# A change to a kernel

A Trainium2 kernel in raw Bass. Each change is traced through the code before it is run; then its result is given, and at the end why.

## The inputs

From the reference program:

~~~python
D_MODEL = 2048
BATCH = 1
SEQ = 256
DEPTH = 1
N_MEM = 256
D_MIX = 2 * D_MODEL
D_SSD = D_MIX // 2
D_SC = D_MIX - D_SSD
SSD_HEADDIM = 64
SSD_HEADS = D_SSD // SSD_HEADDIM
SSD_GROUPS = 4
SSD_STATE = 128
SSD_CONV = 4
SSD_CHUNK = 256
D_XBC = D_SSD + 2 * SSD_GROUPS * SSD_STATE
DT_MIN = 1e-3
DT_MAX = 1e-1
SC_CONV = 3
SC_GROUPS = 16
XA_HEADS = 4
XA_HEADDIM = 128
D_XA = XA_HEADS * XA_HEADDIM
D_FF = ((8 * D_MODEL + 3 * 256 - 1) // (3 * 256)) * 256
NORM_EPS = 1e-5
D_IN_PROJ = D_SSD + D_XBC + SSD_HEADS + 3 * D_SC
IN_SPLITS = [D_SSD,
             D_SSD + D_XBC,
             D_SSD + D_XBC + SSD_HEADS,
             D_SSD + D_XBC + SSD_HEADS + D_SC,
             D_SSD + D_XBC + SSD_HEADS + 2 * D_SC]
CHUNK = 64
Q_BLOCK = 128
HEAD_DIM = 64
N_HEADS_DIFF = D_MODEL // (4 * HEAD_DIM)
N_HEADS_SB = D_MODEL // (4 * HEAD_DIM)
N_HEADS_CH = D_MODEL // (4 * HEAD_DIM)
DIFF_WIDTH = N_HEADS_DIFF * 2 * HEAD_DIM
SB_WIDTH = N_HEADS_SB * HEAD_DIM
def setup_inputs(seed=0):
    out = dict(first_inputs(seed))
    for name, value in second_inputs(seed + 1).items():
        if name != "x":
            out[name + "_2"] = value
    return out
def setup_inputs(seed=0):
    import zlib
    import numpy as np
    out = dict(_drawn_inputs(seed))
    spreads = {}
    factors = {'d_skip': 6.176,
     'ssd_norm': 3.839,
     'sc_norm': 4.28,
     'mem_norm': 8.0,
     'norm_xa': 8.0,
     'norm_ffn': 4.111,
     'lambda_q2_2': 8.0,
     'lambda_k2_2': 7.822,
     'diff_subln_2': 2.747,
     'sb_norm_2': 2.841,
     'ch_norm_2': 2.889,
     'conv_b_2': 7.018,
     'lambda_q1_2': 64.0,
     'lambda_k1_2': 8.0,
     'ffn_norm_2': 3.43}
    for name, (base, spread) in spreads.items():
        noise = np.random.default_rng([zlib.crc32(name.encode()), seed]).standard_normal(out[name].shape)
        drawn = base * np.exp(spread * noise) if base else spread * noise
        out[name] = jnp.asarray(drawn.astype(out[name].dtype))
    for name, factor in factors.items():
        out[name] = (out[name] * factor).astype(out[name].dtype)
    return out
~~~

## The kernel

This version passes the check below. Parts that the changes do not touch are left out, as marked.

~~~python
from contextlib import ExitStack
import numpy as np
import concourse.bass as bass
from concourse import mybir
F32 = mybir.dt.float32
F32R = mybir.dt.float32r
ALU = mybir.AluOpType
ACT = mybir.ActivationFunctionType
AX = mybir.AxisListType.X
P = 128
T = 256
BLK = 128
# ... lines 13 to 27 left out
C1 = [("ident", 128), ("tri", 384), ("mneg", 128)]
# ... lines 29 to 31 left out
    out, at = {}, 0
# ... lines 33 to 53 left out
def gemm_tiles():
    out = []
    for j in range(8):
        out += [("su", j, "H", 0, 16, 2), ("sc", j, "H", 0, 16, 2), ("sb", j, "H", 0, 16, 2)]
# ... lines 58 to 115 left out
def tasks():
    out = [(0, "sqx", 0), (18, "norm", 0), (30, "cr", 0)]
    out += [(END[NUM["sb", j]] // 4, "sc", j) for j in range(8)]
# ... lines 119 to 151 left out
BANKS = {
    "norm": [("b", 0, 2, "norm_mean", 1, 1)],
    "mnorm": [("b", 0, 2, "mnorm_mean", 1, 1)],
    "sc": [("b", 6, 7, "sc_root", 1, 1)],
    "cb": [(f"b{g}", 6 + g, 7 + g, "cb_copy", 4, g + 1) for g in range(4)],
    "dt": [("t", 10, 11, "dt_v", 6, 4), ("n", 17, 18, "dt_v", 6, 6)],
    "xs": [("b", 6, 7, "xs_copy", 1, 1)],
# ... lines 159 to 161 left out
    "dfa": [("s0", 2, 4, "dif_exp", 2, 1), ("s1", 5, 7, "dif_exp", 2, 2), ("t", 12, 13, "dif_copy", 1, 1)],
    "dfb": [("o", 0, 5, "dif_y", 1, 1), ("n", 2, 3, "dif_root", 1, 1)],
    "stk": [("s0", 2, 3, "stk_q", 2, 1), ("s1", 2, 3, "stk_q", 2, 2), ("c0", 12, 13, "stk_z", 2, 1),
            ("c1", 12, 13, "stk_z", 2, 2), ("o", 19, 24, "stk_y", 1, 1), ("n", 21, 22, "stk_root", 1, 1)],
    "bnd": [("s0", 2, 4, "bnd_exp", 2, 1), ("s1", 2, 4, "bnd_exp", 2, 2), ("t0", 9, 10, "bnd_copy", 2, 1),
            ("t1", 9, 10, "bnd_copy", 2, 2), ("o", 12, 17, "bnd_y", 1, 1), ("n", 14, 15, "bnd_root", 1, 1)],
}
def bank_table():
    uses = []
    for at, kind, i in TASKS:
        for name, lo, hi, sem, per, nth in BANKS.get(kind, ()):
            if sem == "y_made":
                lo, hi, value = lo - i, hi - i, made("xo", i)
            else:
                value = per * i + nth
            uses.append((at + lo, at + hi, kind, i, name, sem, value))
    uses.sort(key=lambda u: u[0])
    until, last, out = [-1] * 4, [None] * 4, {}
    for lo, hi, kind, i, name, sem, value in uses:
        free = [b for b in range(4) if until[b] < lo]
        assert free, (kind, i, name, lo)
        b = min(free, key=lambda x: until[x])
        out[kind, i, name] = (b, last[b])
        until[b], last[b] = hi, (sem, value)
    return out
BANK = bank_table()
class Seq:
    def __init__(self, e, sems, own):
        self.e, self.sems, self.own = e, sems, own
        self.count, self.had = {}, {}
        self.at = (own, 0)
    def wait_ge(self, name, n):
        if n > self.had.get(name, 0):
            self.e.wait_ge(self.sems[name], n)
            self.had[name] = n
    def then_inc(self, ins, name=None, n=None):
        name = name or self.own
        n = n or self.count.get(name, 0) + 1
        ins.then_inc(self.sems[name], 1)
        self.count[name] = n
        self.at = (name, n)
class Side:
    def __init__(self, programs):
        self.programs, self.live = programs, []
    def step(self, t):
        for kind, i in TASKS_AT.get(t, ()):
            if kind in self.programs:
                self.live.append(self.programs[kind](i))
        for g in list(self.live):
            if next(g, self) is self:
                self.live.remove(g)
def idle(n):
    for _ in range(n):
        yield
SEMS = (
    "pe_own act_own dve_own pool_own raw0 raw1 raw2 raw3 x0 x1 x2 x3 x4 x5 x6 x7 c1 gains vec mem c2 rel rows hank out "
# ... lines 218 to 224 stand in the diff
    "dif_s dif_max dif_exp dif_w dif_turn dif_copy dif_pv dif_sq dif_n dif_root dif_y "
    "stk_s stk_q stk_ln stk_m stk_c stk_z stk_exp stk_a stk_pv stk_sq stk_n stk_root stk_y "
    "bnd_s bnd_max bnd_exp bnd_w bnd_turn bnd_copy bnd_pv bnd_sq bnd_n bnd_root bnd_y gain_x pool_x"
).split()
class Chip:
    def __init__(self, nc, ctx, d, out):
        def sb(name, shape, dt=F32):
            return ctx.enter_context(nc.sbuf_tensor(name, shape, dt))
        self.d, self.out = d, out
        self.raw = sb("raw", [P, NRAW, SUB])
        self.whi = sb("whi", [P, NW, SUB], F32R)
        self.wlo = sb("wlo", [P, NW, SUB], F32R)
# ... lines 237 to 243 stand in the diff
        self.misc = [PS[:, i, :] for i in range(4, 8)]
        self.sems = {n: ctx.enter_context(nc.semaphore(n)) for n in SEMS}
        g = 12288
        self.vec = AR[:, g:g + NVEC]
        self.c1 = AR[:, g + NVEC:g + NVEC + NC1]
        g += NVEC + NC1
        self.SM = SM = AR[:, g:g + 512]
        g += 512
        self.G = [AR[:, g + 512 * i:g + 512 * i + 512] for i in range(6)]
        self.M = [AR[:, 9728 + 512 * i:10240 + 512 * i] for i in range(5)]
        self.N0, self.N1 = AR[:, 10368:10880], AR[:, 10880:11264]
        self.R = [AR[:, 5120:5632], AR[:, 5632:6144]]
        self.RN, self.RSQ, self.RN2 = AR[:, 17096:17352], SM[:, 224:480], SM[:, 224:480]
        self.SUM, self.SQ = self.G[0], [self.G[1], self.G[2]]
        self.MSUM, self.MSQ, self.RMB = self.M[0], [self.M[1], self.M[2]], self.G[3][:, 0:T]
# ... lines 259 to 265 stand in the diff
        self.dtT, self.nacs, self.arow, self.adt = SM[:, 0:64], SM[:, 64:128], SM[:, 128:160], SM[:, 160:224]
        self.KT, self.VM, self.QT = self.Z[:, 0:1024], self.Z[:, 1024:2048], self.Z[:, 2048:3072]
        self.mcol, self.xstat = SM[:, 200:202], SM[:, 160:192]
        self.g12, self.ucol, self.ucol2 = SM[:, 480:496], SM[:, 496:498], SM[:, 498:500]
        self.cm, self.cu = SM[:, 500:502], SM[:, 502:504]
        self.c2 = AR[:, 9216:9216 + NC2]
        self.lam = SM[:, 0:16]
        self.inv, self.nlam, self.eps_a, self.gain_a = (self.lam[:, i:i + 1] for i in (7, 8, 9, 10))
        self.Q = {"a": AR[:, 0:2048], "b": AR[:, 6144:7168], "c": AR[:, 0:1024]}
        self.K = {"a": AR[:, 2048:4096], "b": AR[:, 7168:8192], "c": AR[:, 1024:2048]}
        self.V = {"a": AR[:, 4096:6144], "b": AR[:, 8192:9216], "c": AR[:, 2048:3072]}
        self.HK = AR[:, 3072:5120]
        self.rows = nc.dram_tensor("rel_rows", [8, 512], F32).ap()
        self.hank = bass.AP(tensor=self.rows.tensor, offset=0, ap=[[1, P], [512, 8], [1, 256]])
        G, M, N0, N1, R = self.G, self.M, self.N0, self.N1, self.R
        self.u = [G[3], G[4]]
        self.sc_v, self.sc_q = [M[0], M[1]], [M[2], M[3]]
        self.bc_q, self.xs_q = [M[0], M[1]], [M[2], M[3], M[4]]
        self.dt_t = [G[5], M[0], M[1]]
        self.ssd_e = [(G[3], G[4]), (G[5], M[0]), (M[1], M[2])]
        self.grp_q = [M[3], M[4]]
        self.xa_p = [G[4], G[5], M[3], M[4]]
        self.f_q, self.f_u = [M[3], M[4]], [G[3], G[4]]
        self.rel, self.lam_q = G[5], G[4]
        self.dif = [(G[3], G[4]), (G[5], M[3]), (M[4], N0), (G[1], G[2])]
        self.stk = [((G[3], G[4]), (G[5], M[3])), ((M[4], N0), (G[1], G[2]))]
        self.bnd = [(R[0], N1, R[1]), (G[3], G[4], G[5]), (M[4], N0, G[1]), (G[0], G[2], M[3])]
    def xt(self, k, n=1):
        return self.X[:, k * T:(k + n) * T]
    def half(self, op, k, n, which):
        return self.op[op][:, k, which, :] if n == 1 else self.op[op][:, k:k + n, which, :]
    def pair(self, op, k):
        return self.op[op][:, k, :, :].rearrange("p a b -> p (a b)")
    def hi(self, op, k, n=1):
        return self.half(op, k, n, 0)
    def lo(self, op, k, n=1):
        return self.half(op, k, n, 1)
    def col(self, name, i=0):
        o = VOFF[name][0] + i
        return self.vec[:, o:o + 1]
    def const(self, name):
        o, w = C1OFF[name]
        return self.c1[:, o:o + w]
    def const2(self, name):
        o, w = C2OFF[name]
        return self.c2[:, o:o + w]
    def gain(self, name, k):
        return self.col(name, k) if name else self.g12[:, k:k + 1]
    def bank(self, kind, i, name):
        return self.misc[BANK[kind, i, name][0]]
def both(r):
    return r.unsqueeze(1).to_broadcast([P, 2, T])
def two(x):
    return x.rearrange("p (a b) -> p a b", a=2)
def norm_dst(c, n):
    eps = c.col("eps5" if n < 4 else "eps6")
# ... lines 322 to 354 left out
def tensor_program(e, c):
    p = Seq(e, c.sems, "pe_own")
    def mm(out, l, r, start, stop):
        return e.matmul(out, l, r, start=start, stop=stop)
    def take(kind, i, name):
        b, last = BANK[kind, i, name]
        if last is not None:
            p.wait_ge(*last)
        return c.misc[b]
    def norm_mm(bank, s, rest, cols):
        mm(bank[:, 0:T], c.ones, s[:, 0:T], True, False)
        last = mm(bank[:, 0:T], c.ones, s[:, T:2 * T], False, rest is None)
        if rest is not None:
            mm(bank[:, 0:T], c.ones, rest[:, 0:T], False, False)
            last = mm(bank[:, 0:T], c.ones, rest[:, T:2 * T], False, True)
        if cols:
            for i in range(2):
                o = bank[:, T + i:T + i + 1]
                mm(o, s[:, i * P:(i + 1) * P], c.ones[:, 0:1], True, False)
                last = mm(o, s[:, T + i * P:T + (i + 1) * P], c.ones[:, 0:1], False, True)
        return last
    def norm(n):
        bank = take("norm", n, "b")
        if n == 0:
            p.wait_ge("c1", 16)
        p.wait_ge("sum_add", 7 * n + (6 if n == 6 else 7))
        if n == 6:
            p.wait_ge("sq", 8 * n + 8)
        p.then_inc(norm_mm(bank, c.SUM, c.SQ[1] if n == 6 else None, n in (3, 4)), "norm_sum")
        yield
    def mnorm(_):
        bank = take("mnorm", 0, "b")
        p.wait_ge("madd", 7)
        p.then_inc(norm_mm(bank, c.MSUM, None, True), "mnorm_sum")
        yield
    def sc(j):
        yield from idle(6)
        bank = take("sc", j, "b")
        p.wait_ge("sc_sq", j + 1)
        p.then_inc(mm(bank, c.ones, c.sc_q[j % 2], True, True), "sc_sum")
        yield
    def cb(_):
        yield from idle(6)
        p.wait_ge("xbc_silu", 4)
        for g in range(4):
            bank = take("cb", 0, f"b{g}")
            mm(bank[:, 0:256], c.BM[:, g * T:g * T + 128], c.CM[:, g * T:(g + 1) * T], True, True)
            p.then_inc(mm(bank[:, 256:384], c.BM[:, g * T + 128:(g + 1) * T], c.CM[:, g * T + 128:(g + 1) * T], True, True),
                       "cb_mm")
            yield
    def dt(_):
        yield from idle(10)
        xv = c.dt_t[0][0:32, 0:T]
        bank = take("dt", 0, "t")
        p.wait_ge("dt_v", 3)
        e.transpose(bank[:, 0:32], xv[:, 0:P], c.ident[0:32, 0:32])
        p.then_inc(e.transpose(bank[:, 32:64], xv[:, P:T], c.ident[0:32, 0:32]), "dt_p")
        yield from idle(7)
        bank = take("dt", 0, "n")
# ... lines 414 to 420 stand in the diff
        q = c.xs_q[j % 3]
        bank = take("xs", j, "b")
        p.wait_ge("xbc_silu", 4 + j + 1)
        for t in range(2):
            for i in range(2):
                last = e.transpose(bank[:, t * T + i * P:t * T + (i + 1) * P], q[:, i * T + t * P:i * T + (t + 1) * P], c.ident)
        p.then_inc(last, "xs_turn")
# ... lines 428 to 445 stand in the diff
        for n, h in enumerate((2 * i, 2 * i + 1)):
            E = c.ssd_e[i % 3][n]
            o = bank[64 * n:64 * n + 64, 0:T]
            p.wait_ge("ssd_e", 2 * i + n + 1)
            mm(o, c.XS[:, 64 * h:64 * h + 64], E[:, 0:256], True, False)
            last = mm(o[:, 128:256], c.XS[:, 2048 + 64 * h:2048 + 64 * h + 64], E[:, 256:384], False, True)
        p.then_inc(last, "ssd_pv")
        yield
    def grp(g):
        yield from idle(4)
        bank = take("grp", g, "b")
        p.wait_ge("grp_sq", g + 1)
        for n in range(4):
            last = mm(bank[:, 0:T], c.ones, c.grp_q[n // 2][:, (n % 2) * T:(n % 2 + 1) * T], n == 0, n == 3)
        p.then_inc(last, "grp_sum")
        yield
    def xa(h):
        yield
        bank = take("xa", h, "s")
        p.wait_ge("xqk", 4)
        for t in range(2):
            last = mm(bank[:, t * T:(t + 1) * T], c.QT[:, h * T + t * P:h * T + (t + 1) * P], c.KT[:, h * T:(h + 1) * T],
                      True, True)
        p.then_inc(last, "xa_s")
        yield from idle(5)
        bank = take("xa", h, "t")
        p.wait_ge("xa_w", h + 1)
        for m in range(2):
            for t in range(2):
                last = e.transpose(bank[:, m * T + t * P:m * T + (t + 1) * P],
                                   c.xa_p[h][:, t * T + m * P:t * T + (m + 1) * P], c.ident)
        p.then_inc(last, "xa_turn")
        yield from idle(9 - h)
        bank = take("xa", h, "o")
        p.wait_ge("xa_copy", h + 1)
        p.wait_ge(*done("wv", 0))
        p.wait_ge(*done("wv", 1))
        for m in range(2):
            last = mm(bank[:, 0:T], c.VM[:, m * 512 + h * P:m * 512 + (h + 1) * P], c.xa_p[h][:, m * T:(m + 1) * T],
                      m == 0, m == 1)
        p.then_inc(last, "xa_pv")
        yield
    def dfa(h):
        yield from idle(2)
        Q, K = c.Q["a"], c.K["a"]
        for n in range(2):
            lo, hi = 64 * n, 64 * n + 64
            bank = take("dfa", h, f"s{n}")
            p.wait_ge("lam_v", 2)
            p.wait_ge("qk", 16)
            mm(bank[:, 0:384], c.Ir, c.Dr, True, False)
            mm(bank[:, 0:128], Q[lo:hi, h * T:h * T + 128], K[lo:hi, h * T:h * T + 128], False, False)
            p.then_inc(mm(bank[:, 128:384], Q[lo:hi, h * T + 128:(h + 1) * T], K[lo:hi, h * T:(h + 1) * T], False, True),
                       "dif_s")
            yield from idle(3)
        yield from idle(4)
        P0 = c.dif[h % 4][0]
        bank = take("dfa", h, "t")
        p.wait_ge("dif_w", h + 1)
        for o in (0, 128, 256):
            last = e.transpose(bank[:, o:o + 128], P0[:, o:o + 128], c.ident)
        p.then_inc(last, "dif_turn")
# ... lines 508 to 510 left out
        bank = take("dfb", h, "o")
# ... lines 512 to 517 left out
        bank = take("dfb", h, "n")
# ... lines 519 to 521 left out
    def stk(i):
        lanes = c.stk[i % 2]
        Q, K, V = c.Q["b"], c.K["b"], c.V["b"]
# ... lines 525 to 542 left out
        bank = take("stk", i, "o")
        for j in range(2):
            p.wait_ge(*done("vb", j))
        for n in range(2):
# ... lines 547 to 550 left out
            last = mm(o[:, 128:256], V[:, 512 + h * 64:512 + h * 64 + 64], z[:, 256:384], False, True)
        p.then_inc(last, "stk_pv")
        yield from idle(2)
        bank = take("stk", i, "n")
# ... lines 555 to 557 left out
    def bnd(i):
        P0, P1, q = c.bnd[i]
        Q, K, V, J = c.Q["c"], c.K["c"], c.V["c"], c.const2("flip")
        yield from idle(2)
        p.wait_ge("hank", 16)
        for n in range(2):
# ... lines 564 to 569 left out
            mm(bank[:, 64:128], c.Ir, c.MCr, False, True)
            mm(bank[:, 128:384], J, hk, True, False)
            mm(bank[:, 128:384], Q[lo:hi, i * T + 128:(i + 1) * T], K[lo:hi, i * T:(i + 1) * T], False, False)
            p.then_inc(mm(bank[:, 320:384], c.Ir, c.MCr, False, True), "bnd_s")
        yield from idle(7)
        for n, W in enumerate((P0, P1)):
            bank = take("bnd", i, f"t{n}")
            p.wait_ge("bnd_w", 2 * i + n + 1)
            for o in (0, 128, 256):
                last = e.transpose(bank[:, o:o + 128], W[:, o:o + 128], c.ident)
            p.then_inc(last, "bnd_turn")
        yield from idle(3)
        bank = take("bnd", i, "o")
        for j in range(2):
            p.wait_ge(*done("vc", j))
        for n, WT in enumerate((P0, P1)):
# ... lines 586 to 589 left out
            last = mm(o[:, 128:256], V[:, 512 + h * 64:512 + h * 64 + 64], WT[:, 256:384], False, True)
        p.then_inc(last, "bnd_pv")
        yield from idle(2)
        bank = take("bnd", i, "n")
# ... lines 594 to 602 left out
    def finish(b, width, last):
        if (b + width) % 8 == 0:
            p.then_inc(last, "sub_done")
# ... lines 606 to 612 left out
    for stage, j, op, k0, K, m in GEMM:
# ... lines 614 to 616 left out
        if stage in WIDE:
            for k in range(k0, k0 + K):
                wh, wl = halves(b, 2)
                for t in range(2):
# ... lines 621 to 624 left out
                    last = mm(out, xh, wl, False, k == k0 + K - 1)
                b = finish(b, 2, last)
            continue
        for i, k in walk(stage, j, K, m):
# ... lines 629 to 632 left out
            if stage in NARROW:
                mm(bank[:, 0:T], wh, c.hi(op, k0 + k), start, False)
                mm(bank[:, 0:T], wh, c.lo(op, k0 + k), False, False)
                last = mm(bank[:, 0:T], wl, c.hi(op, k0 + k), False, stop)
            else:
                mm(bank, wh, c.pair(op, k0 + k), start, False)
                last = mm(bank[:, T:2 * T], wl, c.hi(op, k0 + k), False, stop)
            b = finish(b, 1, last)
    for t in range(N_SLOT, N_SLOT + 4):
        side.step(t)
def scalar_program(e, c):
# ... lines 644 to 658 left out
    def split(s):
# ... lines 660 to 664 left out
        a.then_inc(e.activation(c.whi[:, s % NW, :], c.raw[:, s % NRAW, :], ACT.Copy), "whi")
# ... lines 666 to 680 left out
        a.then_inc(e.activation(r, r, ACT.Exp, scale=-0.5), rooted)
    def norm(n):
        _, r, col = norm_dst(c, n)
        yield
        if col is not None:
            refine(col, c.cm, "col_mean", n - 2, "col_root")
        refine(r, c.SUM[:, 0:T], "norm_mean", n + 1, "norm_root")
        yield
    def msq(_):
        for i in range(8):
            a.wait_ge("mem", 16)
            if i > 2:
                a.wait_ge("madd", i - 2)
            a.then_inc(e.activation(c.MSUM if i == 0 else c.MSQ[i % 2], c.XS[:, 2 * i * T:(2 * i + 2) * T], ACT.Square), "msq")
            yield
    def mnorm(_):
        yield
        refine(c.mcol, c.cm, "mcol_mean", 1, "mcol_root")
        refine(c.RMB, c.MSUM[:, 0:T], "mnorm_mean", 1, "mnorm_root")
        yield
    def mem(_):
        a.wait_ge("sub_done", subs("wo2"))
        for k in range(16):
            a.wait_ge("mem", 16)
            a.then_inc(e.activation(c.hi("H", k), c.XS[:, k * T:(k + 1) * T], ACT.Copy, scale=c.col("mem_norm", k)), "h_hi")
            if k % 2:
                yield
    def sc(j):
        v, q = c.sc_v[j % 2], c.sc_q[j % 2]
        yield from idle(3)
        a.wait_ge("sc_v", j + 1)
        a.then_inc(e.activation(q, v, ACT.Square), "sc_sq")
        yield from idle(3)
        a.wait_ge("sc_sum", j + 1)
        root(q, c.bank("sc", j, "b"), 1.0 / 128, c.col("eps5"), "sc_root")
        yield from idle(3)
        a.wait_ge("sc_gain", j + 1)
        a.then_inc(e.activation(c.hi("Y", 2 * j, 2), two(v), ACT.Copy), "y_hi")
        yield
    def cb(_):
        yield from idle(6)
        for g in range(4):
            a.wait_ge("cb_mm", g + 1)
            a.then_inc(e.activation(c.CB[:, g * 384:(g + 1) * 384], c.bank("cb", 0, f"b{g}")[:, 0:384], ACT.Copy), "cb_copy")
            yield
    def dt(_):
        x, y, _m = c.dt_t
        xv, ab, e1, u1 = (q[0:32, :] for q in (x[:, 0:T], x[:, T:2 * T], y[:, 0:T], y[:, T:2 * T]))
        load(LN_EXP)
        o = VOFF["a_log"][0]
        a.then_inc(e.activation(c.arow, c.vec[:, o:o + 32], ACT.Exp))
        a.wait_ge("dt_v", 1)
        a.then_inc(e.activation(ab, xv, ACT.Abs))
        a.wait_ge(*a.at)
        a.then_inc(e.activation(e1, ab, ACT.Exp, scale=-1.0), "dt_a")
# ... lines 736 to 741 stand in the diff
        a.wait_ge("xs_turn", j + 1)
        dst = c.XS.rearrange("p (t n) -> p t n", t=2)[:, :, j * T:(j + 1) * T]
        a.then_inc(e.activation(dst, c.bank("xs", j, "b").rearrange("p (t n) -> p t n", t=2), ACT.Copy), "xs_copy")
        yield
    def ssd(i):
        load(LN_EXP)
        a.wait_ge("xbc_conv", 12)
        for n, h in enumerate((2 * i, 2 * i + 1)):
            E, bank = c.ssd_e[i % 3][n], c.bank("ssd", i, f"b{n}")
            a.wait_ge("dt_v", 6)
            a.wait_ge("ssd_pv", i - 2) if i > 2 else None
            a.wait_ge("ssd_dec", 2 * i + n + 1)
            a.then_inc(e.activation(E[:, 0:256], bank[:, 0:256], ACT.Exp, bias=c.nacs[:, h:h + 1]))
            a.then_inc(e.activation(E[:, 256:384], bank[:, 256:384], ACT.Exp, bias=c.nacs[:, 32 + h:33 + h]), "ssd_exp")
        yield
    def grp(g):
        for n in range(2):
            a.wait_ge("ssd_z", 4 * g + 4)
            if g:
                a.wait_ge("grp_y", 2 * g)
            z = c.Z[:, (4 * g + 2 * n) * T:(4 * g + 2 * n + 2) * T]
            if n:
                a.then_inc(e.activation(c.grp_q[n], z, ACT.Square), "grp_sq")
            else:
                a.then_inc(e.activation(c.grp_q[n], z, ACT.Square))
        yield from idle(4)
        a.wait_ge("grp_sum", g + 1)
        root(c.grp_q[0][:, 0:T], c.bank("grp", g, "b")[:, 0:T], 1.0 / 512, c.col("eps5"), "grp_root")
        yield from idle(3)
        for n in range(2):
            a.wait_ge("sub_done", subs("z"))
            a.wait_ge("grp_y", 2 * g + n + 1)
            a.then_inc(e.activation(c.hi("H", 4 * g + 2 * n, 2), two(c.Z[:, (4 * g + 2 * n) * T:(4 * g + 2 * n + 2) * T]), ACT.Copy), "h_hi")
            yield from idle(2)
    def xa(h):
        st, Pb = c.xstat[:, 8 * h:8 * h + 8], c.xa_p[h]
        yield from idle(3)
        load(LN_EXP)
        bank = c.bank("xa", h, "s")
        a.wait_ge("xa_max", h + 1)
        a.then_inc(e.activation(Pb[:, 0:T], bank[:, 0:T], ACT.Exp, bias=st[:, 0:1], accum_out=st[:, 2:3]))
        a.then_inc(e.activation(Pb[:, T:2 * T], bank[:, T:2 * T], ACT.Exp, bias=st[:, 1:2], accum_out=st[:, 3:4]), "xa_exp")
        yield from idle(4)
        a.wait_ge("xa_turn", h + 1)
        a.then_inc(e.activation(Pb, c.bank("xa", h, "t"), ACT.Copy), "xa_copy")
        yield from idle(8 - h)
        a.wait_ge("xa_pv", h + 1)
        a.then_inc(e.activation(c.hi("Y", h), c.bank("xa", h, "o")[:, 0:T], ACT.Copy), "y_hi")
        yield
    def const(_):
        g8 = c.rel[0:8, :]
        a.wait_ge("y_made", made("xo", 3))
        e.dma_start(c.c2, c.d["c2"]).then_inc(c.sems["c2"], 16)
        e.dma_start(g8[:, 127:319], c.d["rel"]).then_inc(c.sems["rel"], 16)
        yield from idle(13)
        load(LN_EXP)
# ... lines 798 to 811 left out
    def dfa(h):
# ... lines 813 to 830 left out
        a.then_inc(e.activation(c.dif[h % 4][0][:, 0:384], c.bank("dfa", h, "t")[:, 0:384], ACT.Copy), "dif_copy")
        yield
    def dfb(h):
# ... lines 834 to 842 left out
        a.then_inc(e.activation(c.hi("Y", h), q[:, 0:T], ACT.Copy), "y_hi")
# ... lines 844 to 848 left out
    def stk(i):
# ... lines 850 to 875 left out
        a.then_inc(e.activation(c.hi("Y", 8 + i), q[:, 0:T], ACT.Copy), "y_hi")
        yield
    def bnd(i):
# ... lines 879 to 892 left out
        for n, WT in enumerate((P0, P1)):
            a.wait_ge("bnd_turn", 2 * i + n + 1)
            a.then_inc(e.activation(WT[:, 0:384], c.bank("bnd", i, f"t{n}")[:, 0:384], ACT.Copy), "bnd_copy")
# ... lines 896 to 903 left out
        a.then_inc(e.activation(c.hi("Y", 12 + i), q[:, 0:T], ACT.Copy), "y_hi")
# ... lines 905 to 908 left out
    def values(dst, n, scale, stage, j):
        b, turn = bank_of(stage, j)
        a.wait_ge("sub_done", subs(stage, j))
        for m in range(2):
            ins = e.activation(dst[:, m * n + j * T:m * n + (j + 1) * T], c.acc[b][:, m, 0:T], ACT.Copy,
# ... lines 914 to 918 left out
    def leave(stage, j):
        if stage in ("bc", "xs"):
            i = j if stage == "bc" else 4 + j
            q = c.bc_q[j % 2] if stage == "bc" else c.xs_q[j % 3]
            a.wait_ge("xbc_conv", i + 1)
            a.then_inc(silu(c.Z[:, j * 512:(j + 1) * 512] if stage == "bc" else q, q), "xbc_silu")
        elif stage == "z":
            z = c.Z[:, j * 512:(j + 1) * 512]
            a.wait_ge("z_made", j + 1)
            a.then_inc(silu(z, z), "z_silu")
# ... lines 929 to 944 left out
        elif stage[0] == "u":
# ... lines 946 to 948 left out
            a.then_inc(e.activation(c.hi("Y", 2 * (j - 8 * part), 2), two(q), ACT.Copy), "y_hi")
        elif stage in NEXT or stage in NORM:
            a.wait_ge(*done(stage, j))
            if stage in NEXT:
                version, gain = NEXT[stage]
                op = MADE[version][0]
                for k in (2 * j, 2 * j + 1):
                    a.then_inc(e.activation(c.hi(op, k), c.xt(k), ACT.Copy, scale=c.gain(gain, k)),
# ... lines 957 to 966 left out
    def h0(k):
        a.wait_ge(f"x{k // 2}", 16)
        a.then_inc(e.activation(c.hi("H", k), c.xt(k), ACT.Copy, scale=c.col("norm_mix", k)), "h_hi")
# ... lines 970 to 990 left out
def vector_program(e, c):
    v = Seq(e, c.sems, "dve_own")
# ... lines 993 to 997 left out
    def lo(op, k, n, src, gain=None):
# ... lines 999 to 1002 left out
        if gain is None:
            v.then_inc(e.tensor_tensor(c.lo(op, k, n), src, hi, ALU.subtract), made_)
        else:
            v.then_inc(e.scalar_tensor_tensor(c.lo(op, k, n), src, gain, hi, ALU.mult, ALU.subtract), made_)
    def split(s):
# ... lines 1008 to 1010 left out
        v.then_inc(e.tensor_tensor(c.wlo[:, s % NW, :], c.raw[:, s % NRAW, :], c.whi[:, s % NW, :].bitcast(F32), ALU.subtract), "wlo")
# ... lines 1012 to 1031 left out
        bank = c.bank("norm", n, "b")
# ... lines 1033 to 1036 left out
        yield from idle(2)
        if col is not None:
            newton(col, c.cm, c.cu, "col_root", n - 2)
        newton(r, c.SUM[:, 0:T], c.SUM[:, T:2 * T], "norm_root", n + 1, "norm_ok")
        yield
    def mnorm(_):
        bank = c.bank("mnorm", 0, "b")
        v.wait_ge("mnorm_sum", 1)
        mean(c.cm, bank[:, T:T + 2], c.col("eps5"), "mcol_mean")
        mean(c.MSUM[:, 0:T], bank[:, 0:T], c.col("eps5"), "mnorm_mean")
        yield from idle(2)
        newton(c.mcol, c.cm, c.cu, "mcol_root", 1)
        newton(c.RMB, c.MSUM[:, 0:T], c.MSUM[:, T:2 * T], "mnorm_root", 1, "mnorm_ok")
        yield
    def mem(_):
        for k in range(16):
            lo("H", k, 1, c.XS[:, k * T:(k + 1) * T], c.col("mem_norm", k))
            if k % 2:
                yield
    def sc(j):
        x, q = c.sc_v[j % 2], c.sc_q[j % 2]
        yield from idle(8)
        v.wait_ge("sc_root", j + 1)
        for i in range(2):
            v.then_inc(e.scalar_tensor_tensor(x[:, i * T:(i + 1) * T], x[:, i * T:(i + 1) * T], c.col("sc_norm", 2 * j + i),
                                              q[:, i * T:(i + 1) * T], ALU.mult, ALU.mult), "sc_gain" if i else None)
        yield from idle(2)
        lo("Y", 2 * j, 2, x)
        yield
    def dt(_):
        x, y, m = c.dt_t
        xv, ab, e1, u1 = (q[0:32, :] for q in (x[:, 0:T], x[:, T:2 * T], y[:, 0:T], y[:, T:2 * T]))
        mk, rc = m[0:32, 0:T], m[0:32, T:2 * T]
        v.wait_ge(*v.at)
        v.then_inc(e.tensor_scalar(xv, xv, c.col("dt_bias")[0:32, :], None, ALU.add), "dt_v")
        v.wait_ge("dt_a", 1)
        v.then_inc(e.tensor_scalar(u1, e1, 1.0, None, ALU.add), "dt_v")
        yield from idle(2)
        v.wait_ge("dt_a", 2)
        v.then_inc(e.tensor_scalar(u1, u1, -1.0, None, ALU.add))
        v.wait_ge(*v.at)
        v.then_inc(e.tensor_scalar(mk, u1, 0.0, None, ALU.is_equal))
        yield
        v.wait_ge(*v.at)
        v.then_inc(e.tensor_tensor(u1, u1, mk, ALU.add))
        v.then_inc(e.tensor_tensor(ab, ab, mk, ALU.add))
        v.wait_ge(*v.at)
        v.then_inc(e.reciprocal(rc, u1))
        v.then_inc(e.tensor_tensor(ab, ab, e1, ALU.mult))
        v.wait_ge(*v.at)
        v.then_inc(e.tensor_tensor(ab, ab, rc, ALU.mult))
        v.wait_ge(*v.at)
        v.then_inc(e.scalar_tensor_tensor(xv, xv, 0.0, ab, ALU.max, ALU.add), "dt_v")
        yield from idle(7)
        v.wait_ge("dt_p", 1)
        v.then_inc(e.tensor_copy(c.dtT, c.bank("dt", 0, "t")[:, 0:64]), "dt_v")
# ... lines 1093 to 1107 stand in the diff
            E, g = c.ssd_e[i % 3][n], h // 8
            cb = c.CB[:, g * 384:(g + 1) * 384]
            v.wait_ge("cb_copy", g + 1)
            v.wait_ge("ssd_exp", 2 * i + n + 1)
            v.then_inc(e.scalar_tensor_tensor(E[:, 0:256], cb[:, 0:256], c.dtT[:, h:h + 1], E[:, 0:256], ALU.mult, ALU.mult))
            v.then_inc(e.scalar_tensor_tensor(E[:, 256:384], cb[:, 256:384], c.dtT[:, 32 + h:33 + h], E[:, 256:384], ALU.mult, ALU.mult))
            v.wait_ge(*v.at)
            for o in (0, 256):
                v.then_inc(e.scalar_tensor_tensor(E[:, o:o + 128], c.ident, c.col("d_skip", h), E[:, o:o + 128], ALU.mult, ALU.add),
                           "ssd_e" if o else None)
        yield from idle(8)
        z = c.Z[:, i * T:(i + 1) * T]
        v.wait_ge("ssd_pv", i + 1)
        v.wait_ge("z_silu", i // 2 + 1)
        v.then_inc(e.tensor_tensor(z, c.bank("ssd", i, "o")[:, 0:T], z, ALU.mult), "ssd_z")
        yield
    def grp(g):
        r = c.grp_q[0][:, 0:T]
        yield from idle(6)
        for n in range(2):
            v.wait_ge("grp_root", g + 1)
            for i in range(2):
                k = 4 * g + 2 * n + i
                z = c.Z[:, k * T:(k + 1) * T]
                v.then_inc(e.scalar_tensor_tensor(z, z, c.col("ssd_norm", k), r, ALU.mult, ALU.mult), "grp_y" if i else None)
            yield
            lo("H", 4 * g + 2 * n, 2, c.Z[:, (4 * g + 2 * n) * T:(4 * g + 2 * n + 2) * T])
            yield
    def xa(h):
        st, Pb = c.xstat[:, 8 * h:8 * h + 8], c.xa_p[h]
        yield from idle(2)
        v.wait_ge("xa_s", h + 1)
        v.then_inc(e.tensor_reduce(st[:, 0:2], c.bank("xa", h, "s").rearrange("p (t n) -> p t n", t=2), AX, ALU.max, negate=True), "xa_max")
        yield from idle(2)
        v.wait_ge("xa_exp", h + 1)
        v.then_inc(e.reciprocal(st[:, 4:6], st[:, 2:4]))
        v.wait_ge(*v.at)
        for t in range(2):
            v.then_inc(e.tensor_scalar(Pb[:, t * T:(t + 1) * T], Pb[:, t * T:(t + 1) * T], st[:, 4 + t:5 + t], None, ALU.mult),
                       "xa_w" if t else None)
        yield from idle(11 - h)
        lo("Y", h, 1, c.bank("xa", h, "o")[:, 0:T])
        yield
    def const(_):
        lam, lv, q = c.lam, c.const2("lam"), c.lam_q
        v.then_inc(e.tensor_tensor(c.g12, c.vec[:, VOFF["norm_final"][0]:VOFF["norm_final"][0] + 16],
                                   c.vec[:, VOFF["attn_norm_2"][0]:VOFF["attn_norm_2"][0] + 16], ALU.mult))
        yield from idle(12)
        v.wait_ge("c2", 16)
        v.then_inc(e.tensor_copy(c.Dr, c.const2("dist")), "lam_v")
        v.then_inc(e.tensor_copy(c.MCr, c.const2("mc")), "lam_v")
        yield
        for i in range(2):
            v.then_inc(e.tensor_tensor(q[:, 64 * i:64 * i + 64], lv[:, 128 * i:128 * i + 64], lv[:, 128 * i + 64:128 * i + 128], ALU.mult))
        v.wait_ge(*v.at)
        v.then_inc(e.tensor_reduce(lam[:, 0:2], q[:, 0:128].rearrange("p (a b) -> p a b", a=2), AX, ALU.add), "lam_v")
        yield from idle(3)
        v.wait_ge("lam_a", 1)
        v.then_inc(e.tensor_tensor(lam[:, 4:5], lam[:, 2:3], lam[:, 3:4], ALU.subtract))
# ... lines 1167 to 1185 left out
        v.then_inc(e.tensor_copy(g8[:, 0:127], g8[:, 127:128].to_broadcast([8, 127])))
        v.then_inc(e.tensor_copy(g8[:, 319:511], g8[:, 318:319].to_broadcast([8, 192])))
# ... lines 1188 to 1303 left out
    def mix(j):
        u, x = c.u[j % 2], c.sc_v[j % 2]
# ... lines 1306 to 1316 left out
    def leave(stage, j):
# ... lines 1318 to 1334 left out
        elif stage == "sc":
            gather(c.sc_v[j % 2], stage, j)
            if j:
                mix(j)
        elif stage == "sb":
            u, x = c.u[j % 2], c.sc_v[j % 2]
# ... lines 1341 to 1348 left out
            v.then_inc(e.tensor_tensor(x, u, x, ALU.mult), "sc_v")
        elif stage in ("bc", "xs"):
# ... lines 1351 to 1355 left out
            if stage == "bc":
                v.wait_ge("y_made", made("sc", 13 + 2 * j)) if j < 2 else None
                v.wait_ge("xbc_silu", j - 1) if j > 1 else None
            else:
                v.wait_ge("xs_turn", j - 2) if j > 2 else None
            for i in range(2):
                conv(q[:, i * T:(i + 1) * T], u[:, i * T:(i + 1) * T], lambda n: c.col("ssd_conv_w", n * 24 + i0 + i),
                     c.col("ssd_conv_b", i0 + i), 4, "xbc_conv" if i else None)
        elif stage == "dt":
            b, turn = bank_of(stage, j)
            v.wait_ge("xbc_silu", 4)
            v.wait_ge("sub_done", subs(stage, j))
            v.then_inc(e.tensor_tensor(c.dt_t[0][0:32, 0:T], c.acc[b][0:32, 0, 0:T], c.RN[0:32, :], ALU.mult), f"acc{b}", turn + 1)
        elif stage == "z":
            z = c.Z[:, j * 512:(j + 1) * 512]
            v.wait_ge("cb_copy", 4)
            gather(z, stage, j)
            v.then_inc(times(z, z, c.RN), "z_made")
        elif stage == "wq":
            q = c.QT[:, j * 512:(j + 1) * 512]
            gather(q, stage, j)
            v.wait_ge("norm_ok", 2)
            v.then_inc(e.scalar_tensor_tensor(two(q), two(q), 128.0 ** -0.5, both(c.RN), ALU.mult, ALU.mult), "xqk")
        elif stage == "wk":
            k = c.KT[:, j * 512:(j + 1) * 512]
            gather(k, stage, j)
            v.wait_ge("mnorm_ok", 1)
            v.then_inc(times(k, k, c.RMB), "xqk")
        elif stage[0] == "g":
            f = int(stage[1])
            q, u = c.f_q[j % 2], c.f_u[j % 2]
            gather(q, stage, j)
            v.wait_ge("norm_ok", 3 if f == 0 else 6)
            v.then_inc(times(q, q, c.RN), "ffn_gate")
            v.wait_ge(*v.at)
            if f:
                for i in range(2):
                    conv(u[:, i * T:(i + 1) * T], q[:, i * T:(i + 1) * T], lambda m: c.col("conv_w_2", m * 44 + 2 * j + i),
                         c.col("conv_b_2", 2 * j + i), 3, "ffn_conv" if i else None)
                q = u
            v.wait_ge("ffn_silu", 22 * f + j + 1)
            v.then_inc(times(q, q, c.RN))
        elif stage[0] == "u":
            f, part = int(stage[1]), j // 8
            q = c.f_u[j % 2] if f else c.f_q[j % 2]
            t = c.f_q[j % 2] if f else c.f_u[0]
            gather(t, stage, j)
            v.then_inc(e.tensor_tensor(q, t, q, ALU.mult), "ffn_up")
            v.wait_ge(*v.at)
            lo("Y", 2 * (j - 8 * part), 2, q)
        elif stage in RESIDUAL:
            b, turn = bank_of(stage, j)
            v.wait_ge("sub_done", subs(stage, j))
            x = two(c.xt(2 * j, 2))
            if stage not in NARROW:
                v.wait_ge(*v.at)
                v.then_inc(e.tensor_tensor(x, x, c.acc[b][:, :, T:2 * T], ALU.add))
            v.wait_ge(*v.at)
            v.then_inc(e.tensor_tensor(x, x, c.acc[b][:, :, 0:T], ALU.add), f"acc{b}", turn + 1)
    def follow(stage, j):
        if stage in NEXT:
            version, gain = NEXT[stage]
            for k in (2 * j, 2 * j + 1):
# ... lines 1419 to 1425 stand in the diff
    side = Side({"norm": norm, "mnorm": mnorm, "mem": mem, "sc": sc, "dt": dt, "ssd": ssd, "grp": grp, "xa": xa, "const": const,
                 "cr": cr, "mid": mid, "dfa": dfa, "dfb": dfb, "stk": stk, "bnd": bnd})
    v.wait_ge("gains", 16)
    for k in range(2):
        lo("H", k, 1, c.xt(k), c.col("norm_mix", k))
    for s in range(NW):
        split(s)
        if s < 4:
            for k in range(4 * s + 2, min(4 * s + 6, 16)):
                lo("H", k, 1, c.xt(k), c.col("norm_mix", k))
    v.wait_ge("vec", 16)
    leave_at, follow_at = leaving(lambda stage: 0), leaving(lambda stage: LO_LAG)
    for t in range(N_SLOT):
        if t % 2:
            split(t // 2 + NW)
        for stage, j in leave_at.get(t, ()):
            leave(stage, j)
        for stage, j in follow_at.get(t, ()):
            follow(stage, j)
        side.step(t)
    for t in range(N_SLOT, N_SLOT + 4):
        side.step(t)
    v.wait_ge("norm_ok", 7)
    for k in range(16):
        if k % 4:
            v.then_inc(e.scalar_tensor_tensor(c.xt(k), c.xt(k), c.col("final_norm_2", k), c.RN, ALU.mult, ALU.mult), "gain_x")
def gpsimd_program(e, c):
    g = Seq(e, c.sems, "pool_own")
    def add(n, i):
        g.wait_ge("sq", 8 * n + i + 1)
        g.wait_ge("sum_add", 7 * n + i - 1)
        g.then_inc(e.tensor_tensor(c.SUM, c.SUM, c.SQ[i % 2], ALU.add), "sum_add")
    def sqx(_):
        for i in range(1, 8):
            yield
            add(0, i)
    def msq(_):
        for i in range(1, 8):
            yield
            g.wait_ge("msq", i + 1)
            g.wait_ge("madd", i - 1)
            g.then_inc(e.tensor_tensor(c.MSUM, c.MSUM, c.MSQ[i % 2], ALU.add), "madd")
    def mid(_):
        yield from idle(2)
        for i in range(1, 8):
            yield
            add(4, i)
    side = Side({"sqx": sqx, "msq": msq, "mid": mid})
    leave_at = leaving(lambda stage: LAG.get(stage, 0))
    for t in range(N_SLOT):
        for stage, j in leave_at.get(t, ()):
            if stage in NORM and 0 < j < (7 if stage == "d12" else 8):
                add(NORM[stage], j)
        side.step(t)
    g.wait_ge("sq", 56)
    for k in range(0, 16, 4):
# ... lines 1482 to 1505 left out
def tiles(w, stage=None, m=2):
    K, M = w.shape[0] // P, w.shape[1] // P
# ... lines 1508 to 1539 left out
    parts, at = [], 0
# ... lines 1541 to 1592 left out
~~~

## The check

Each version is built for the chip and then run in the instruction-level simulator with its race detector on. The run must end, and the outputs must be finite and agree with the reference within bounds. A version can fail by a data race, a semaphore race, a deadlock, NaN or inf, wrong values, a read of memory that it has not written, or a refusal by the build. The simulator fills memory that was never written with NaN and refuses most reads of bytes that still belong to an earlier tile.

## Change 1, to the kernel above

~~~diff
--- before.py
+++ after.py
@@ -218,7 +218,7 @@
     "whi wlo sub_done acc0 acc1 h_hi h_made y_hi y_made cr "
     "sq sum_add norm_sum norm_mean norm_root norm_ok col_mean col_root "
     "msq madd mnorm_sum mnorm_mean mnorm_root mnorm_ok mcol_mean mcol_root "
-    "sc_conv sc_sq sc_sum sc_root sc_gain sc_v xbc_conv xbc_silu cb_mm cb_copy dt_v dt_a dt_p xs_turn xs_copy z_made z_silu "
+    "sc_conv sc_sq sc_sum sc_root sc_gain sc_v xbc_conv xbc_silu cb_mm cb_copy dt_v dt_a dt_p acs_hi xs_turn xs_copy z_made z_silu "
     "ssd_dec ssd_exp ssd_e ssd_pv ssd_z grp_sq grp_sum grp_root grp_y "
     "xa_s xa_max xa_exp xa_w xa_turn xa_copy xa_pv xqk qk ffn_gate ffn_up ffn_conv ffn_silu "
     "lam_v lam_a fill rr mid_x "
@@ -237,7 +237,7 @@
         self.X = sb("X", [P, 16 * T])
         self.op = {"H": sb("H", [P, 16, 2, T], F32R), "Y": sb("Y", [P, 16, 2, T], F32R)}
         self.CR = sb("CR", [P, 640], F32R)
-        self.ADT = sb("ADT", [P, 4, 32], F32R)
+        self.SEL = sb("SEL", [P, 32], F32R)[0:64, :]
         self.AR = AR = sb("AR", [P, 17352])
         PS = ctx.enter_context(nc.psum_tensor("PS", [P, 8, 512], F32))
         self.acc = [PS[:, 2 * i:2 * i + 2, :] for i in range(2)]
@@ -259,7 +259,7 @@
         self.ident, self.tri = self.const("ident"), self.const("tri")
         self.ones = self.tri[:, 128:256]
         CR = self.CR
-        self.TRIr, self.MNr, self.Ir = CR[:, 0:384], CR[:, 384:512], CR[:, 512:640]
+        self.ACS, self.MNr, self.Ir = CR[0:64, 0:384], CR[:, 384:512], CR[:, 512:640]
         self.Dr, self.MCr = CR[:, 0:384], CR[:, 384:448]
         self.Z, self.XS, self.CB = AR[:, 0:4096], AR[:, 4096:8192], AR[:, 8192:9728]
         self.BM, self.CM = self.Z[:, 0:1024], self.Z[:, 1024:2048]
@@ -414,7 +414,13 @@
         p.wait_ge("dt_v", 5)
         mm(bank[:, 0:32], c.tri[:, 0:128], c.adt[:, 0:32], True, True)
         mm(bank[:, 32:64], c.ones, c.adt[:, 0:32], True, False)
-        p.then_inc(mm(bank[:, 32:64], c.tri[:, 0:128], c.adt[:, 32:64], False, True), "dt_p")
+        mm(bank[:, 32:64], c.tri[:, 0:128], c.adt[:, 32:64], False, True)
+        row = bank[0:64, 128:384]
+        for o in (0, 32):
+            mm(row[o:o + 32, :], c.adt[:, 0:32], c.tri[:, 0:256], True, False)
+        for o in (0, 32):
+            last = mm(row[o:o + 32, 128:256], c.adt[:, 32:64], c.tri[:, 0:128], False, True)
+        p.then_inc(last, "dt_p")
         yield
     def xs(j):
         yield from idle(6)
@@ -428,18 +434,12 @@
         yield
     def ssd(i):
         p.wait_ge("dt_v", 6)
-        p.wait_ge("cr", 3)
+        p.wait_ge("cr", 4)
         for n, h in enumerate((2 * i, 2 * i + 1)):
             bank = take("ssd", i, f"b{n}")
-            w0 = [c.ADT[:, 2 * q, h:h + 1].to_broadcast([P, P]) for q in range(2)]
-            w1 = [c.ADT[:, 2 * q + 1, h:h + 1].to_broadcast([P, P]) for q in range(2)]
-            mm(bank[:, 0:384], w0[0], c.TRIr, True, False)
-            mm(bank[:, 0:384], w0[1], c.TRIr, False, False)
-            for q in range(2):
-                for o in (128, 256):
-                    mm(bank[:, o:o + 128], w1[q], c.TRIr[:, 0:128], False, False)
-            mm(bank[:, 0:128], c.Ir, c.MNr, False, False)
-            p.then_inc(mm(bank[:, 256:384], c.Ir, c.MNr, False, True), "ssd_dec")
+            mm(bank[:, 0:384], c.SEL[:, h:h + 1].to_broadcast([64, P]), c.ACS, True, False)
+            ends = bank.rearrange("p (a b) -> p a b", a=2)[:, :, 0:128]
+            p.then_inc(mm(ends, c.Ir, c.MNr.unsqueeze(1).to_broadcast([P, 2, P]), False, True), "ssd_dec")
         yield from idle(6)
         bank = take("ssd", i, "o")
         p.wait_ge("xs_copy", i // 2 + 1)
@@ -736,6 +736,11 @@
         load(LN)
         a.wait_ge("dt_v", 2)
         a.then_inc(e.activation(ab, u1, ACT.Ln), "dt_a")
+        yield from idle(17)
+        row = c.bank("dt", 0, "n")[0:64, 128:384]
+        a.wait_ge("dt_p", 2)
+        a.then_inc(e.activation(c.ACS[:, 0:256], row, ACT.Copy))
+        a.then_inc(e.activation(c.ACS[:, 256:384], row[:, 128:256], ACT.Copy), "acs_hi")
         yield
     def xs(j):
         yield from idle(6)
@@ -1093,15 +1098,15 @@
         v.wait_ge(*v.at)
         for t in range(2):
             v.then_inc(e.scalar_tensor_tensor(c.adt[:, t * 32:(t + 1) * 32], c.dtT[:, t * 32:(t + 1) * 32], -1.0, c.arow,
-                                              ALU.mult, ALU.mult))
-        v.wait_ge(*v.at)
-        v.then_inc(e.tensor_copy(c.ADT[:, 0:2, :], c.adt))
-        v.wait_ge(*v.at)
-        v.then_inc(e.tensor_tensor(c.ADT[:, 2:4, :], c.adt, c.ADT[:, 0:2, :].bitcast(F32).rearrange("p a b -> p (a b)"),
-                                   ALU.subtract), "dt_v")
+                                              ALU.mult, ALU.mult), "dt_v" if t else None)
         yield from idle(7)
         v.wait_ge("dt_p", 2)
-        v.then_inc(e.tensor_scalar(c.nacs, c.bank("dt", 0, "n")[:, 0:64], -1.0, None, ALU.mult), "dt_v")
+        bank = c.bank("dt", 0, "n")
+        v.then_inc(e.tensor_scalar(c.nacs, bank[:, 0:64], -1.0, None, ALU.mult))
+        v.wait_ge("acs_hi", 1)
+        low = c.ACS[32:64, :]
+        v.then_inc(e.tensor_tensor(low[:, 0:256], bank[32:64, 128:384], low[:, 0:256].bitcast(F32), ALU.subtract))
+        v.then_inc(e.tensor_tensor(low[:, 256:384], bank[32:64, 256:384], low[:, 256:384].bitcast(F32), ALU.subtract), "dt_v")
         yield
     def ssd(i):
         for n, h in enumerate((2 * i, 2 * i + 1)):
@@ -1419,7 +1424,8 @@
                 lo(MADE[version][0], k, 1, c.xt(k), c.gain(gain, k))
     def cr(_):
         v.wait_ge("c1", 16)
-        v.then_inc(e.tensor_copy(c.CR[:, 0:384], c.tri), "cr")
+        for o in (0, 32):
+            v.then_inc(e.tensor_copy(c.SEL[o:o + 32, :], c.ident[o:o + 32, o:o + 32]), "cr")
         v.then_inc(e.tensor_copy(c.MNr, c.const("mneg")), "cr")
         v.then_inc(e.tensor_copy(c.Ir, c.ident), "cr")
         yield
~~~

### Trace

1. The hunks, in order.
- SEMS: adds `acs_hi`.
- `ADT` [128, 4, 32] is replaced by `SEL` [128, 32] F32R, viewed on partitions 0:64.
- `TRIr` is replaced by `ACS = CR[0:64, 0:384]`, aliasing `Dr`.
- Tensor `dt`: four new matmuls into bank ("dt", 0, "n"), partitions 0:64, columns 128:384. `dt_p` moves to the last one.
- Tensor `ssd`: waits `cr` 4; eight matmuls become two, reading `SEL`, `ACS`, `Ir`, `MNr`.
- Scalar `dt`: after `idle(17)`, waits `dt_p` 2, copies that bank into `ACS`, raises `acs_hi`.
- Vector `dt`: the `ADT` split goes; the fifth `dt_v` moves; after `nacs`, waits `acs_hi` and subtracts into `ACS[32:64]`; the sixth `dt_v` moves to the last subtract.
- Vector `cr`: two `SEL` copies replace the `tri` copy.

2. Semaphore counts. `cr`: two `SEL` copies, `MNr`, `Ir` give 4, matching `p.wait_ge("cr", 4)`. `dt_v`: bias add 1, `u1` 2, softplus 3, `dtT` 4, `adt` at t = 1 gives 5, the last subtract 6. The bank table entry `("n", 17, 18, "dt_v", 6, 6)` gives 6·0 + 6 = 6. `dt_p` is 1 after the transposes, 2 after the new last matmul. `acs_hi` has one increment and one wait. Each has a single incrementing engine. The t = 0 `adt` write carries `dve_own`, and t = 1 carries `dt_v`, the same "last of a group" form as `ssd_e`; the vector queue is strict FIFO. Counts agree.

3. Shapes and space. New first matmul: lhsT `adt[:, 0:32]` is [128, 32], rhs `tri[:, 0:256]`, output [32, 256] at partition 0 or 32, a legal column tile start. `SEL` takes 128 bytes per partition against 512 for `ADT`. `ssd`: lhsT [64, 128], rhs [64, 384], output [128, 384]. `ends` covers columns 0:128 and 256:384, the two places the old code masked; the rhs is [128, 2, 128]. The subtract has one PSUM input, and all operands start at partition 32. Whether the builder accepts a zero-step moving operand, the Trainium skill does not say; nothing below depends on it.

4. Written-bits in bank "n". The Trainium skill, "PSUM — Partial Sum Buffer", states that a start matmul clears bits, not data, over the whole bank in the quadrants it writes. The groups for columns 0:32 and 32:64 are closed before the new ones begin, so their data stays. o = 0 clears quadrant 0 and writes columns 128:384; o = 32 does the same in quadrant 1, which is independent. The second loop adds onto columns 256:384 where the bits are set. Sound.

5. Values. `ones = tri[:, 128:256]`, so `row[h, t]` is the running sum of `adt` for chunk 0, and for t ≥ 128 the chunk-0 total plus the chunk-1 running sum. Old columns 256:384 used `tri[:, 256:384]`, whose contents are left out; `nacs[:, 32 + h]` includes the chunk-0 total, so the exponent needs it, and the new copy `row[:, 128:256]` supplies it. `SEL[k, h]` is 1 at k = h and k = 32 + h, so the product is high part plus low part for head h. For h = 0, 16, 31 the rows are (0, 32), (16, 48), (31, 63). The arithmetic holds.

6. Order of the slots. `Side.step` runs the first segment in the task's own slot, so `idle(n)` moves code n slots on. Tensor: `idle(10)`, transposes at 10, `idle(7)`, bank "n" at 17, matching the table. Scalar: one `idle(17)` after the `Ln`; lines above the hunk may add yields but are not printed, so the copy falls at 17 or later. Vector: 2 + 1 + 7 = slot 10 for `dtT`, plus 7 = 17, plus any yield in unprinted lines. The scalar copy waits only for `dt_p` 2, which needs `dt_v` 5 from slot 10. Scalar `ssd` waits `dt_v` 6, which now needs `acs_hi`; a cycle would need an `ssd` task placed before the copy. Tensor `ssd` already waits `dt_v` 6, raised near slot 17. The task offsets are left out, so no deadlock is shown.

7. Readers of bank "n" after `dt_p` reaches 2. Scalar:
`a.wait_ge("dt_p", 2)`
`e.activation(c.ACS[:, 0:256], row, ACT.Copy)`, reading partitions 0:64, columns 128:384.
Vector:
`v.wait_ge("dt_p", 2)`
`e.tensor_scalar(c.nacs, bank[:, 0:64], -1.0, None, ALU.mult)`, reading partitions 0:128, columns 0:64.
Both are in one bank, and share quadrants 0 and 1. Is either ordered after the other? `v.wait_ge("acs_hi", 1)` stands after the `nacs` instruction, so it does not hold that instruction back. The `nacs` instruction raises only `dve_own`, which the scalar engine never waits on. The highest `dt_v` wait of the scalar engine before the copy is 2; a wait for 6 before it would be a cycle, since 6 needs `acs_hi`. Both are released by the same increment. The PSUM page of the Trainium skill states that two engines on one bank × quadrant collide, a scalar read against a vector read included, even at disjoint columns, and that guarding goes by bank × quadrant, not address. In the old code the vector engine was this bank's only reader. The pair is unordered by any semaphore on every schedule: a PSUM bank conflict.

8. The subtracts. They follow `acs_hi` 1, raised by the second copy. The first copy precedes it on the scalar FIFO and writes disjoint columns. The two subtracts touch `low[:, 0:256]` and `low[:, 256:384]`, no shared bytes, and neither reads `nacs`. Bank release at `dt_v` 6 comes after both engines' reads. Closed by `v.wait_ge("acs_hi", 1)`.

9. First writes. `CR[0:64, 0:384]` is no longer filled by `cr`; the scalar copies write it all before the subtracts, and tensor `ssd` reads it after `dt_v` 6. `SEL[0:64]` is written whole before `cr` 4. `CR[64:128, 0:384]` is read only as `Dr`, written whole in `const`, with `dfa` waiting `lam_v` 2. The `Dr` overwrite follows `c2`, whose DMA waits `y_made` of the `xo` stage, unchanged by the diff.

10. Removed waits. The two `v.wait_ge(*v.at)` guarded only the `ADT` copy and subtract. `adt` is now read by the tensor engine alone, after `dt_v` 5. Nothing is lost.

11. Weighing. Counts, written-bits, values and first writes close. The build question of step 3 and the slot placement of step 6 are possibilities with no printed line behind them. The fault of step 7 is structural: scalar and vector reads of bank "n", quadrants 0 and 1, with no semaphore between them. The forecast is a data race report in the `dt` task; a pass would need the detector to let two reads of one bank go.

Verdict before the run: it fails with a data race (chance of passing: 22 in 100).

### Result

The version failed with a data race.

~~~text
PsumBankConflict: PSUM bank conflict (core 0): DVE READ(PS) and the earlier Activation READ(PS) both use PSUM bank 7, partitions 0-31, and nothing orders them: the earlier instruction is Activation instruction #204 and engine DVE is only synchronized with Activation instructions through #202.
Prior Instruction I-2454 : ACT Activation out=[dt.float32r@CR_set+256:[[640, 64], [1, 128]]] in=[dt.float32@PS_set+3840:[[4096, 64], [1, 128]], 0, 1, 0] func=ActivationFunctionType.Copy  update:S[acs_hi]++1
Current Instruction I-6577 : DVE TensorScalarPtr wait:S[dt_p]>=2 out=[dt.float32@AR_set+13572:[[17352, 128], [1, 64]]] in=[dt.float32@PS_set+3584:[[4096, 128], [1, 64]], -1] op0=AluOpType.mult reverse0=False op1=AluOpType.bypass reverse1=False apply_transpose=False is_tensor_scalar_addr=False is_scalar_tensor_tensor=False is_tensor_tensor_scan=False negate_second_output=False  update:S[dve_own]++1
~~~

## Trying a fix

Step 7 found this fault: DVE's `nacs` read (I-6577, `dt_p` 2) and the second `ACS` copy (I-2454, Activation #204, `acs_hi`) share bank 7 unordered; DVE knows Activation only through #202. `acs_hi` must be awaited before `nacs`; the subtracts already need it, so no semaphore is added.

~~~diff
--- before.py
+++ after.py
@@ -1103,6 +1103,6 @@
         v.wait_ge("dt_p", 2)
         bank = c.bank("dt", 0, "n")
+        v.wait_ge("acs_hi", 1)
         v.then_inc(e.tensor_scalar(c.nacs, bank[:, 0:64], -1.0, None, ALU.mult))
-        v.wait_ge("acs_hi", 1)
         low = c.ACS[32:64, :]
         v.then_inc(e.tensor_tensor(low[:, 0:256], bank[32:64, 128:384], low[:, 0:256].bitcast(F32), ALU.subtract))
~~~

With the wait first, all three vector reads of bank "n" follow both scalar copies, and `dt_v` 6 still releases the bank after every read. No count or space changes. The wait moves over one instruction that the scalar engine never waits for before its copies, so no new cycle arises. What remains is a second fault hidden behind the stop, in the `ssd` matmuls or the later overwrite of `CR`; both look ordered. Chance of passing: 88 in 100.

The patched version passed the check.

The run confirms that one moved wait clears the report and that the build, values and remaining order of the patched version hold in the simulator; it was not run on a chip. The patch cures the fault: all three vector reads of the bank now follow both scalar copies. It gives up the overlap of the `nacs` read with those copies and keeps the whole change. The word "must" in the try is too strong: the pair could also be ordered the other way, by holding the scalar copies until an increment raised by the `nacs` read.

## Why change 1 failed

The rule that decides the case comes from the Trainium skill, "PSUM — Partial Sum Buffer": two engines must not access one bank × quadrant together, reads against reads and disjoint columns included. Before the change no printed scalar line read bank ("dt", 0, "n"), so the `dt_p` wait alone was enough for the `nacs` read. By that page a chip would be harmed when the reads overlap, with a collision error and wrong read data (not run).

The trace in hindsight. The forecast was right, and step 7 decided it. It quoted the first scalar copy; the message names the second, which raises `acs_hi`, and both are unordered alike. One side remark of step 6 is false: it allows for yields in unprinted lines of the scalar and vector `dt`, but both are printed whole between the kernel and the diff, so the scalar copies and the `nacs` read all fall exactly 17 slots into the task; the verdict does not rest on it. The pass settles two doubts: the build accepts the zero-step moving operand of step 3, and the patched version shows no simulator deadlock from the slot placement of step 6, with values in bounds as step 5 argued. Steps 5, 6 and 9 rested on left-out lines: the contents of `tri`, the task offsets, and other users of `CR`.

To carry over. When a change makes a second engine read or write a PSUM bank, check that every access of that bank and quadrant by the other engine is ordered against it by a semaphore, including old reads of disjoint columns. A wait placed after an instruction does not hold that instruction.
